# A change to a kernel

A Trainium2 kernel in raw Bass. Each change is traced through the code before it is run; then its result is given, and at the end why.

## The inputs

From the reference program:

~~~python
D_MODEL = 2048
BATCH = 1
SEQ = 512
DEPTH = 1
CHUNK = 64
HEAD_DIM = 64
EPS = 1e-6
MASK_VALUE = -1e30
A_Q_HEADS = 16
A_KV_HEADS = 4
A_GROUP = A_Q_HEADS // A_KV_HEADS
A_WINDOW = 128
A_WINDOW_CHUNKS = A_WINDOW // CHUNK
ROPE_THETA = 500000.0
ROT_DIM = HEAD_DIM // 4
B_HEADS = 16
B_LEFT_CHUNKS = 8
B_BAND = (B_LEFT_CHUNKS + 1) * CHUNK
REL_MIN = -(CHUNK - 1)
REL_MAX = 256
N_REL = REL_MAX - REL_MIN + 1
A_Q_W = A_Q_HEADS * HEAD_DIM
A_KV_W = A_KV_HEADS * HEAD_DIM
B_W = B_HEADS * HEAD_DIM
IN_W = A_Q_W + 2 * A_KV_W + 3 * B_W + 2 * D_MODEL
PEER_HEADS = 8
PEER_KEYS = 128
PEER_EXPERTS = PEER_KEYS * PEER_KEYS
PEER_QDIM = 256
PEER_HALF = PEER_QDIM // 2
PEER_TOPK = 16
TOKEN_BLOCK = 128
kernel_name = "hybrid_swa_sink_chunkrel_peer"
_drawn_inputs = setup_inputs
def setup_inputs(seed: int = 0) -> dict:
    key = jax.random.key(seed)
    ks = jax.random.split(key, 20)
    f32 = jnp.float32
    nrm = lambda k, shape, sc: jax.random.normal(k, shape, f32) * sc
    L = DEPTH
    return {
        'x': nrm(ks[0], (BATCH, SEQ, D_MODEL), 1.0),
        'norm1_gain': 1.0 + nrm(ks[1], (L, D_MODEL), 0.02),
        'w_in': nrm(ks[2], (L, D_MODEL, IN_W), D_MODEL ** -0.5),
        'b_gate': nrm(ks[3], (L, 2 * D_MODEL), 0.02),
        'q_norm_a': 1.0 + nrm(ks[4], (L, HEAD_DIM), 0.02),
        'k_norm_a': 1.0 + nrm(ks[5], (L, HEAD_DIM), 0.02),
        'attn_sinks': nrm(ks[6], (L, A_Q_HEADS), 0.5),
        'q_norm_b': 1.0 + nrm(ks[7], (L, HEAD_DIM), 0.02),
        'k_norm_b': 1.0 + nrm(ks[8], (L, HEAD_DIM), 0.02),
        'rel_bias': nrm(ks[9], (L, B_HEADS, N_REL), 0.1),
        'w_branch_a': nrm(ks[10], (L, A_Q_W, D_MODEL), A_Q_W ** -0.5),
        'w_branch_b': nrm(ks[11], (L, B_W, D_MODEL), B_W ** -0.5),
        'w_out': nrm(ks[12], (L, D_MODEL, D_MODEL), D_MODEL ** -0.5),
        'norm2_gain': 1.0 + nrm(ks[13], (L, D_MODEL), 0.02),
        'peer_w_query': nrm(ks[14], (L, D_MODEL, PEER_HEADS * PEER_QDIM), D_MODEL ** -0.5),
        'peer_sub_keys1': nrm(ks[15], (L, PEER_HEADS, PEER_KEYS, PEER_HALF), PEER_HALF ** -0.5),
        'peer_sub_keys2': nrm(ks[16], (L, PEER_HEADS, PEER_KEYS, PEER_HALF), PEER_HALF ** -0.5),
        'peer_down': nrm(ks[17], (L, PEER_EXPERTS, D_MODEL), D_MODEL ** -0.5),
        'peer_up': nrm(ks[18], (L, PEER_EXPERTS, D_MODEL), PEER_HEADS ** -0.5),
    }
def setup_inputs(seed=0):
    import zlib
    import numpy as np
    out = dict(_drawn_inputs(seed))
    spreads = {}
    factors = {'norm1_gain': 4.901,
     'b_gate': 8.0,
     'q_norm_a': 8.0,
     'k_norm_a': 7.778,
     'attn_sinks': 8.0,
     'q_norm_b': 8.0,
     'k_norm_b': 8.0,
     'rel_bias': 3.658,
     'norm2_gain': 8.0}
    for name, (base, spread) in spreads.items():
        noise = np.random.default_rng([zlib.crc32(name.encode()), seed]).standard_normal(out[name].shape)
        drawn = base * np.exp(spread * noise) if base else spread * noise
        out[name] = __import__('jax').numpy.asarray(drawn.astype(out[name].dtype))
    for name, factor in factors.items():
        out[name] = (out[name] * factor).astype(out[name].dtype)
    return out
~~~

## The kernel

This version passes the check below. Parts that the changes do not touch are left out, as marked.

~~~python
import numpy as np
import concourse.bass as bass
from concourse import mybir
from contextlib import ExitStack
D = 2048
S = 512
P = 128
CT = D // P
TT = S // P
HD = 64
EPS = 1e-6
A_PAIRS = 8
# ... lines 13 to 16 left out
TOPK = 16
KEYS = 128
EXPERT_TILES = 128
# ... lines 20 to 25 left out
B_OUT = B_BRANCH + 16
B_QUERY = B_OUT + 16
# ... lines 28 to 52 stand in the diff
ACT = mybir.ActivationFunctionType
ALU = mybir.AluOpType
# ... lines 55 to 66 left out
def build(nc, x_t, w_stream, small, keys_t, rel_ext, consts, down_rows, up_rows, out):
    ctx = ExitStack()
    with ctx:
        sem = lambda name: ctx.enter_context(nc.semaphore(name))
        K = 1024
        BASE = 16512
        def at(name, kb, cols, dt=F32):
            return nc.alloc_sbuf_tensor_at(name, [P, cols], dt, offset=BASE + int(kb * K))
# ... lines 75 to 77 left out
        cst = at("cst", 48, 4 * 128)
        ident, head_ones, rot_t, ones = (cst[:, 128 * k:128 * k + 128] for k in range(4))
# ... lines 80 to 86 stand in the diff
        s_all = at("s_all", 149, TT * 16 * KEYS)
        gate_buf = at("gate_buf", 149, KEYS * GT)
        e_home = [("w_e0", 0), ("w_e1", 8), ("w_e2", 109), ("w_e3", 40)]
        e_raw = [at(f"{n}_raw", kb, 2048) for n, kb in e_home]
        e_lo = [at(f"{n}_lo", kb, 2048, F32R) for n, kb in e_home]
        e_hi = [at(f"w_e_hi{s}", kb, 2048, F32R) for s, kb in enumerate((16, 32, 24))]
# ... lines 93 to 99 stand in the diff
        act_hi = [[at(f"act_hi{s}_{e}", kb + 1.5 * e, TD, F32R) for e in range(4)] for s, kb in enumerate((173, 85))]
        act_lo = [[at(f"act_lo{s}_{e}", kb, TD, F32R) for e, kb in enumerate(homes)]
# ... lines 102 to 105 left out
        hn_hi, hn_lo = at("hn_hi", 85, CT * S, F32R), at("hn_lo", 117, CT * S, F32R)
# ... lines 107 to 124 left out
        mean2, root2, newt2 = (at(n, 203 + k / 32, TT) for k, n in enumerate(["mean2", "root2", "newt2"]))
        keys = at("keys", 191, 16 * KEYS)
# ... lines 127 to 133 stand in the diff
        top_v = at("top_v", 205, 64)
        top_p, top_a, top_b = (at(n, 205.25 + k / 4, 64, U32) for k, n in enumerate(["top_p", "top_a", "top_b"]))
        top_f = at("top_f", 206, 128)
        tv_sum, tv_rec = at("tv_sum", 206.5, 32), at("tv_rec", 206.625, 32)
# ... lines 138 to 141 left out
        ps = ctx.enter_context(nc.psum_tensor("ps", [P, 8, 512], F32))
        by_row = ps[:, ROWS:ROWS + 4, :].rearrange("p b c -> p (b c)")
        bias_skew = nc.dram_tensor("bias_skew", [16, P * 640], F32).ap()
# ... lines 145 to 151 stand in the diff
        s_cols, s_const = sem("columns_in"), sem("consts_in")
# ... lines 153 to 178 left out
        down_out = sem("down_out_of_psum")
# ... lines 180 to 186 stand in the diff
        gel_out = [sem(f"gelu_stored{s}") for s in range(2)]
        tv_sub, tv_exp, tk_done, tk_tr = sem("top_shifted"), sem("top_exp"), sem("topk_done"), sem("topk_transposed")
        root_ready = sem("h_rstd_columns")
        gthi_ready, idx_ready = sem("gate_hi_ready"), sem("indices_ready")
        oh_ready, g_mm, g_sb, g_dma = sem("one_hots"), sem("gates_mm"), sem("gates_sb"), sem("gates_stored")
        up_in = [sem(f"up_in{s}") for s in range(2)]
        gel_ready, a_mul, a_hi, a_lo = sem("gelu_in_psum"), sem("act_product"), sem("act_hi_ready"), sem("act_lo_ready")
        acc_done, s_out = sem("acc_done"), sem("out_stored")
# ... lines 195 to 200 stand in the diff
        def _(sp):
            def load_x(k):
                sp.dma_start(x_raw[:, 2048 * k:2048 * (k + 1)], x_t[:, 2048 * k:2048 * (k + 1)]).then_inc(s_x[k], 16)
            sp.dma_start(raw[0][:, :], w_stream[0]).then_inc(raw_in[0], 16)
# ... lines 205 to 207 left out
            sp.dma_start(raw[1][:, :], w_stream[1]).then_inc(raw_in[1], 16)
            load_x(3)
            sp.dma_start(cst[:, 0:512], consts[:, 0:512]).then_inc(s_const, 16)
            sp.dma_start(mask_a[:, :], consts[:, 512:768]).then_inc(s_const, 16)
# ... lines 212 to 217 stand in the diff
                    need(sp, lo_ready, 2 * i + s - 1)
                    src = w_stream[2 * i + s] if isinstance(i, int) else w_stream[bass.ds(2 * i + s, 1)].rearrange("a p c -> (a p) c")
                    sp.dma_start(raw[s][:, :], src).then_inc(raw_in[s], 16)
            repeat(sp, B_DOWN // 2, load, 1)
            def load_experts(j):
                b = B_DOWN + j
                if j < 2:
                    sp.wait_ge(hi_ready, b - 1)
                    sp.wait_ge(lo_ready, b - 1)
                else:
                    sp.wait_ge(quarters, 4 * max(B_DOWN, b - 3))
# ... lines 229 to 235 stand in the diff
                sp.wait_ge(acc_done, CT * (GROUPS - 1) + f + 1)
                sp.dma_start(out[:, S * f:S * f + TD], h_dense[:, TD * f:TD * (f + 1)]).then_inc(s_out, 16)
            sp.wait_ge(s_out, 16 * CT + 16)
        @block.gpsimd
        def _(pool):
# ... lines 241 to 245 left out
            def low(j):
                b = B_DOWN + j
# ... lines 248 to 260 stand in the diff
                split(i)
            low(0)
            issued = 0
            for t in range(2 * EXPERT_TILES):
                if t + 1 < 2 * EXPERT_TILES:
                    low(t + 1)
                if t == 1:
# ... lines 268 to 275 stand in the diff
                    issued += 1
        @block.scalar
        def _(act):
            def hi(base, j, i=0, per=4):
# ... lines 280 to 283 left out
                nc.scalar.activation(whi[s][:, :], raw[s][:, :], ACT.Copy).then_inc(hi_ready, 1)
            def take(b, s, dst):
                act.wait_ge(quarters, 4 * b + 4)
                nc.scalar.activation(dst, ps[:, MAIN + s, :], ACT.Copy).then_inc(tile_out, 1)
# ... lines 288 to 295 left out
            def take_v(t, dst):
                act.wait_ge(vt_ready, t + 1)
                nc.scalar.activation(dst, ps[:, AUX, :], ACT.Copy).then_inc(v_sb, 1)
            def take_gate(b, s, slot, gi, stored):
# ... lines 300 to 303 left out
                act.dma_start(dst, g_raw[slot][:, :]).then_inc(g_out[slot], 16)
            def keys_of(kind, s):
                return min(s % 4 + 1, 2 if kind == "A" else 4)
            def step(kind, k, a):
# ... lines 308 to 314 left out
                if k < 8:
                    n, r = keys_of(kind, k) * P, k % 2
                    act.wait_ge(s_sm, 8 * a + k + 1)
                    e = nc.scalar.activation(sc[r][:, 0:n], sc[r][:, 0:n], ACT.Exp, bias=negm[:, r:r + 1],
                                             accum_out=psm[:, r:r + 1])
# ... lines 320 to 480 left out
            for t in range(CT):
# ... lines 482 to 485 left out
                if t % 4 == 3:
                    act.dma_start(h_dense_dram[t // 4].rearrange("p (c t) -> p c t", c=4),
                                  h_by_chunk[:, t - 3:t + 1, 0:TD]).then_inc(h_stored, 16)
            act.dma_start(h_sparse_dram.rearrange("p (c t) -> p c t", c=CT), h_by_chunk[:, :, TD:S]).then_inc(h_stored, 16)
# ... lines 490 to 495 left out
            def query_out(t, r):
                act.wait_ge(quarters, 4 * (B_QUERY + t) + 4)
                need(act, ks_mm, t - 1)
                nc.scalar.activation(q_sb[r][:, :], ps[:, MAIN + r, :], ACT.Copy).then_inc(qsb_ready, 1)
            def queries(i):
                for f in range(4):
# ... lines 502 to 509 left out
                    if isinstance(t, int) and t == CT - 2:
# ... lines 511 to 516 stand in the diff
                                             scale=1.0 / D).then_inc(y02, 1)
            def peer_hi(j):
# ... lines 519 to 521 left out
                nc.scalar.activation(e_hi[j % 3][:, :], e_raw[j % 4][:, :], ACT.Copy).then_inc(hi_ready, 1)
            def scaled_hi(c):
                act.wait_ge(h_scaled, c + 1)
                act.wait_ge(quarters, 4 * (B_DOWN - 1) + (TD * (c + 1) - 1) // (4 * S) + 1)
# ... lines 526 to 546 left out
            def gates_out(n):
# ... lines 548 to 554 left out
                nc.scalar.activation(quad(g_first[:, :]) if q == 0 else in_group(q), quad(ps[:, GB, :]),
                                     ACT.Copy).then_inc(g_sb, 1)
# ... lines 557 to 559 left out
            def load_group(g, s):
                src = gel_dram[g] if isinstance(g, int) else gel_dram[bass.ds(g, 1)].rearrange("a p c -> (a p) c")
                act.dma_start(gel_in[s][:, :], src).then_inc(up_in[s], 16)
                act.dma_start(g_exp[s][:, :].rearrange("p (g c) -> p g c", g=GATE_GROUPS),
                              g_view[:, :, bass.ds(g, 1), :].rearrange("p g k c -> p (g k) c")).then_inc(up_in[s], 16)
            def act_high(n, s, e):
                act.wait_ge(a_mul, n + 1)
                nc.scalar.activation(act_hi[s][e][:, :], ps[:, PROD, 0:TD], ACT.Copy).then_inc(a_hi, 1)
            def gel_copy(n, s, e):
                act.wait_ge(up_in[s], 32 * (n // 8) + 32)
                need(act, a_lo, n)
                nc.scalar.activation(ps[:, PROD, 0:TD], gel_in[s][:, TD * e:TD * (e + 1)], ACT.Copy).then_inc(gel_ready, 1)
            def down(t):
# ... lines 573 to 576 left out
                nc.scalar.activation(gel_all[g % 2][:, TD * e:TD * (e + 1)], ps[:, MAIN + t % 2, 0:TD],
                                     ACT.Gelu).then_inc(down_out, 1)
# ... lines 579 to 584 stand in the diff
                    nc.scalar.activation(tv_all[:, :], tv_all[:, :], ACT.Exp).then_inc(tv_exp, 1)
# ... lines 586 to 611 stand in the diff
            act.dma_start(h_sparse[:, :], h_sparse_dram).then_inc(h3_in, 16)
            def up(i):
                for gg in range(2):
                    g = 2 * i + gg
                    if g + 2 < GROUPS:
                        act.wait_ge(a_lo, 4 * g + 4)
                        load_group(g + 2, gg)
                    more, n = g + 1 < GROUPS, 4 * g + 4
                    for q in range(4):
                        if q == 0 and more:
                            gel_copy(n, 1 - gg, 0)
                        if q == 3 and more:
                            act_high(n + 3, 1 - gg, 3)
                        if EXPERT_TILES + 4 * g + q + 2 < 2 * EXPERT_TILES:
                            peer_hi(EXPERT_TILES + 4 * g + q + 2)
# ... lines 627 to 634 stand in the diff
            for i in range(GROUPS // 2):
                up(i)
        @block.vector
        def _(v):
# ... lines 639 to 652 left out
            def rope(t, src, dst):
# ... lines 654 to 657 left out
                vec.tensor_tensor(dst, dst, rope_t[:, :], ALU.add).then_inc(rope_done, 1)
# ... lines 659 to 843 left out
            def add_square(t):
# ... lines 845 to 847 left out
                vec.tensor_tensor(ss2[:, :], ss2[:, :], sq2[:, :], ALU.add).then_inc(ss2_done, 1)
# ... lines 849 to 878 left out
            vec.scalar_tensor_tensor(out=root2[:, :], in0=newt2[:, :], scalar=1.5, in1=root2[:, :],
                                     op0=ALU.add, op1=ALU.mult).then_inc(root_ready, 1)
            v.drain()
            vec.tensor_tensor(diag[:, :].rearrange("p (i c) -> p i c", i=TT),
                              ident.rearrange("p (o c) -> p o c", o=1).to_broadcast([P, TT, P]),
                              root2[:, :].rearrange("p (i o) -> p i o", o=1).to_broadcast([P, TT, P]),
                              ALU.mult).then_inc(diag_ready, 1)
# ... lines 886 to 891 stand in the diff
                vec.tensor_tensor(hf, hf, rstd_h[:, 0:TD], ALU.mult).then_inc(h_scaled, 1)
# ... lines 893 to 949 left out
            def sparse_indices(first, last):
                part = slice(first, last)
                vec.scalar_tensor_tensor(out=idx3_f[:, part], in0=i1_all[:, P * SPARSE + first:P * SPARSE + last],
                                         scalar=float(KEYS), in1=i2_all[:, P * SPARSE + first:P * SPARSE + last],
# ... lines 954 to 974 stand in the diff
                    top_of_heads(lo, hi, pr)
# ... lines 976 to 994 left out
            for j in range(12, 16):
                dot(j)
# ... lines 997 to 1008 stand in the diff
            v.drain()
# ... lines 1010 to 1015 stand in the diff
            v.wait_ge(gthi_ready, 1)
# ... lines 1017 to 1020 left out
            def one_hots(n):
                r = n % 2
                need(v, g_mm, n - 1)
                for t in range(4):
                    tok = slice(4 * n + t, 4 * n + t + 1)
                    vec.tensor_scalar(oh2[r][:, KEYS * t:KEYS * (t + 1)], key_line, i2_t[:, tok], None, ALU.is_equal)
# ... lines 1027 to 1045 stand in the diff
                vec.tensor_tensor(act_, act_, g_exp[s][:, :].rearrange("p (g k t) -> p g k t", k=4, t=GT)[:, :, e, :],
                                  ALU.mult).then_inc(a_mul, 1)
            def low(n, s, e):
# ... lines 1049 to 1078 stand in the diff
                add_dense(g, 0)
# ... lines 1080 to 1086 stand in the diff
                add_dense(g, 3)
                add_dense(g, 4)
# ... lines 1089 to 1095 stand in the diff
                add_dense(g, 7)
                add_dense(g, 8)
# ... lines 1098 to 1104 stand in the diff
                add_dense(g, 11)
                add_dense(g, 12)
                if more:
                    product(n + 3, s, 3)
                add_dense(g, 13)
# ... lines 1110 to 1116 stand in the diff
                v.drain()
        @block.tensor
        def _(pe):
            mm = nc.tensor.matmul
            def stream(b, s, tiles, extras=None, before=None, width=S):
# ... lines 1122 to 1124 left out
                extras = extras or {}
# ... lines 1126 to 1145 left out
            def sum_heads(t, waits=()):
# ... lines 1147 to 1149 left out
                mm(ps[:, AUX, :], head_ones, sq[:, :], start=True, stop=True).then_inc(ss_ready, 1)
            def rotate(t, norm, src):
                pe.wait_ge(nrm_done, norm + 1)
                mm(ps[:, AUX, :], rot_t, src, start=True, stop=True).then_inc(rot_ready, 1)
# ... lines 1154 to 1173 left out
            def step(kind, G, k, a):
# ... lines 1175 to 1180 left out
                if k < 8:
                    hf, i, ts = where(k)
                    rows = slice(HD * hf, HD * hf + HD)
# ... lines 1184 to 1258 left out
            def spread_rstd():
                pe.wait_ge(diag_ready, 1)
                mm(ps[:, SPREAD, :], ones, diag[:, :], start=True, stop=True).then_inc(rstd2_mm, 1)
            hn = operand(hn_hi, hn_lo)
            pe.wait_ge(keys_in, 16)
            def key_scores(t, r):
                pe.wait_ge(qsb_ready, t + 1)
                need(pe, sall, t - 1)
                for i in range(TT):
# ... lines 1268 to 1277 stand in the diff
                m.then_inc(turned, 1)
            def queries(i):
                for f in range(4):
                    t = 4 * i + f
                    before = (lambda c: (hlo_ready, c + 1)) if isinstance(t, int) and t == 0 else None
# ... lines 1283 to 1288 stand in the diff
            queries(0)
            with pe.Fori(1, 3) as i:
                queries(i)
# ... lines 1292 to 1298 stand in the diff
                pe.wait_ge(tk_done, 1)
                turn_topk(tv_all, GB)
# ... lines 1301 to 1312 left out
            for t in range(EXPERT_TILES):
                extras = {12 + 24 * k: [lambda n=n: gates(n)]
                          for k, n in enumerate(n for n in range(N_GATES) if GATE_TILE[n] == t)}
                if t == 0:
                    extras = {6: [lambda: key_scores(CT - 1, 1)]}
                if t == T_TURN:
                    extras = {24: [turn_values_and_i1]}
                if t == T_TURN + 1:
                    extras = {24: [turn_i2]}
                stream(B_DOWN + t, t % 2, [(MAIN + t % 2, (down_out, t - 1), scaled)], extras,
                       before=(lambda c: (slo_ready, c + 1)) if t == 0 else None, width=TD)
            pe.wait_ge(g_sb, N_GATES)
            def turn_sum():
                pe.wait_ge(acc3_sb, 4)
                for c in range(CT):
                    m = nc.tensor.transpose(ps[:, ROWS + c // 4, P * (c % 4):P * (c % 4) + P],
# ... lines 1329 to 1346 stand in the diff
    rot = HD // 4
    for base in (0, HD):
        for k in range(rot // 2):
# ... lines 1350 to 1355 stand in the diff
    inv = (np.float32(500000.0) ** (-np.arange(0, rot, 2, dtype=np.float32) / np.float32(rot))).astype(np.float32)
    ang = np.arange(S, dtype=np.float32)[None, :] * inv[:, None]
    c[:, 896:1408] = 1.0
    for base in (0, HD):
        for part in (0, rot // 2):
            rows = slice(base + part, base + part + rot // 2)
# ... lines 1362 to 1364 left out
def lay_out(a):
# ... lines 1366 to 1402 left out
    out = dict(x_t=x_t, w_stream=w, small=small, keys_t=keys_t, rel_ext=ext, consts=shape_constants(),
               down_rows=a["peer_down"][0], up_rows=a["peer_up"][0])
# ... lines 1405 to 1415 left out
~~~

## The check

Each version is built for the chip and then run in the instruction-level simulator with its race detector on. The run must end, and the outputs must be finite and agree with the reference within bounds. A version can fail by a data race, a semaphore race, a deadlock, NaN or inf, wrong values, a read of memory that it has not written, or a refusal by the build. The simulator fills memory that was never written with NaN and refuses most reads of bytes that still belong to an earlier tile.

## Change 1, to the kernel above

~~~diff
--- before.py
+++ after.py
@@ -28,25 +28,36 @@
 B_DOWN = B_QUERY + 16
 B_UP = B_DOWN + EXPERT_TILES
 N_BLOCKS = B_UP + 4 * GROUPS
-TD = 384
+XT = 32
+TD = S - P - XT
 SPARSE = TT - 1
-GATE_GROUPS = 12
-GT = TD // GATE_GROUPS
+SPT = P + XT
+COPIES = P // XT
+GT = 32
+GATE_GROUPS = TD // GT
 N_GATES = TD // 4
 PAIRS = HEADS * TOPK
+NX = PAIRS // COPIES
 SLOTS = 4
 T_EXP = 20
 T_TURN = 23
 T_GATES = 26
 GATE_TILE = [T_GATES + 5 * n // 6 for n in range(N_GATES)]
+EARLY_PAIRS = 6 * TOPK
 FIRST_ROWS = 24
-EARLY_PAIRS = 6 * TOPK
 FIRST_USED = [4, 9, 12, 14, 17, 20]
-DOT_TILE = [T_GATES + 5 * j // 6 for j in range(PAIRS - FIRST_ROWS)]
-T_ACT = DOT_TILE[-1] + 1
-ADD_TILE = list(range(T_ACT + 1, EXPERT_TILES - 3))
-ADD_TILE += [EXPERT_TILES + 1 + j for j in range(PAIRS - len(ADD_TILE))]
-T_SPARSE_OUT = ADD_TILE[-1] + 3
+TURN_X = PAIRS
+DOT_X = TURN_X + 1
+ADD_X = DOT_X + NX
+ADD_3 = ADD_X + NX
+N_ITEMS = ADD_3 + PAIRS
+T_ACT = T_GATES + (ADD_X - 1 - FIRST_ROWS) * 18 // 25 + 1
+ITEM_TILE = [T_GATES + (i - FIRST_ROWS) * 18 // 25 if i < ADD_X else T_ACT + 1 + (i - ADD_X) * 3 // 4
+             for i in range(FIRST_ROWS, N_ITEMS)]
+tile_of = lambda i: ITEM_TILE[i - FIRST_ROWS]
+T_FIRST = 112
+T_SUM_X = tile_of(ADD_3 - 1) + 1
+T_SPARSE_OUT = tile_of(N_ITEMS - 1) + 3
 MAIN, AUX, SC, TR, YB = 0, 2, 3, 5, 7
 KS, GB, PROD, SUMS, SPREAD, ROWS = 2, 2, 3, 6, 7, 4
 F32, F32R, U32 = mybir.dt.float32, mybir.dt.float32r, mybir.dt.uint32
@@ -80,7 +91,7 @@
         mask_a = at("mask_a", 51, 256)
         iota = at("iota", 52, 128)
         cols = at("cols", 52.5, N_COLS)
-        qscaled = at("qscaled", 52.875, 2)
+        qscaled = at("qscaled", 52.84375, 2)
         xn_hi, xn_lo = at("xn_hi", 53, CT * S, F32R), at("xn_lo", 85, CT * S, F32R)
         y_hi, y_lo = at("y_hi", 53, CT * S, F32R), at("y_lo", 85, CT * S, F32R)
         h = at("h", 53, CT * S)
@@ -93,7 +104,9 @@
         rows = [at(f"expert_rows{s}", 53 + 8 * s, D) for s in range(SLOTS)]
         sn_hi, sn_lo = at("sn_hi", 85, CT * TD, F32R), at("sn_lo", 117, CT * TD, F32R)
         h_dense = at("h_dense", 149, CT * TD)
-        h_sparse = at("h_sparse", 141, CT * P)
+        h_sparse = at("h_sparse", 129, CT * SPT)
+        acc_x = at("acc_x", 97, D)
+        hn_x = at("hn_x", 181, D)
         oh2 = [at(f"oh2_{s}", 165 + 2 * s, 512) for s in range(2)]
         g_oh = [at(f"g_oh_{s}", 169 + 4 * s, 512) for s in range(2)]
         g_first = at("g_first", 177, 512)
@@ -127,7 +140,12 @@
         q_sb = [at(f"q_sb{s}", 199 + 2 * s, S) for s in range(2)]
         rstd_h = at("rstd_h", 50, S)
         gel_all = [at("gel_all0", 191, 4 * TD), at("gel_all1", 141, 4 * TD)]
-        idx3, idx3_f, act3 = at("idx3", 206.75, PAIRS, U32), at("idx3_f", 207.25, PAIRS), at("act3", 198, PAIRS)
+        idx3, idx3_f, acts = at("idx3", 206.75, PAIRS, U32), at("idx3_f", 207.25, PAIRS), at("acts", 198, PAIRS + NX)
+        fold = at("fold", 52.875, XT)
+        idx_2, idx_x, gate_x = at("idx_2", 197, PAIRS, U32), at("idx_x", 197.5, NX, U32), at("gate_x", 197.75, NX)
+        root_3, root_x = at("root_3", 198.75, 1), at("root_x", 198.8125, 1)
+        gate_3 = at("gate_3", 204.5, PAIRS)
+        of_extra = slice(P - XT, P)
         i1_all, i2_all, tv_all = (at(n, 181 + 2 * k, S) for k, n in enumerate(["i1_all", "i2_all", "tv_all"]))
         cand = at("cand", 187, TT * 256)
         tk_v, tk_i, tk_if = at("tk_v", 203.5, 128), at("tk_i", 204, 128, U32), at("tk_if", 204.5, 128)
@@ -145,7 +163,8 @@
         gate_dram = nc.dram_tensor("gate_dram", [N_GATE, P, S], F32).ap()
         gel_dram = nc.dram_tensor("gel_dram", [GROUPS, P, 4 * TD], F32).ap()
         h_dense_dram = nc.dram_tensor("h_dense_dram", [4, P, 4 * TD], F32).ap()
-        h_sparse_dram = nc.dram_tensor("h_sparse_dram", [P, CT * P], F32).ap()
+        h_sparse_dram = nc.dram_tensor("h_sparse_dram", [P, CT * SPT], F32).ap()
+        hn_x_dram = nc.dram_tensor("hn_x_dram", [P, D], F32).ap()
         g_dram = nc.dram_tensor("g_dram", [GATE_GROUPS, P, KEYS * GT], F32).ap()
         s_x = [sem(f"x_in{k}") for k in range(4)]
         warm = sem("scratch_cleared")
@@ -180,7 +199,10 @@
         expert_in = [sem(f"expert_tile_in{s}") for s in range(4)]
         idx3_ready, row_used = sem("sparse_indices"), sem("expert_row_used")
         row_in = [sem(f"expert_rows_in{s}") for s in range(SLOTS)]
-        pre3_ready, gelu3_ready, act3_ready = sem("sparse_pre_ready"), sem("sparse_gelu_ready"), sem("sparse_act_ready")
+        x_turned, x_sb, x_stored = sem("extra_tokens_turned"), sem("extra_tokens_sb"), sem("extra_tokens_stored")
+        idx2_ready, idx_x_in, gate_x_in, root_x_in = (sem(n) for n in ("extra_indices", "extra_indices_in", "extra_gates_in", "extra_rstd_in"))
+        x_ready, acc_x_sb, fold_in, fold_mm = sem("extra_rows_ready"), sem("extra_sum_sb"), sem("fold_in"), sem("extra_sum_folded")
+        pre3_ready, gelu3_ready = sem("sparse_pre_ready"), sem("sparse_gelu_ready")
         h_in, h3_in = sem("h_dense_in"), sem("h_sparse_in")
         acc3_sb, acc3_tr, h3_done = sem("sparse_sum_sb"), sem("sparse_sum_turned"), sem("sparse_h_done")
         keys_in, qsb_ready, ks_mm, sall = sem("keys_in"), sem("query_sb"), sem("key_scores_mm"), sem("key_scores")
@@ -195,6 +217,8 @@
         block = ctx.enter_context(nc.Block())
         def raw_count(base, j, i, per=4):
             return 16 * ((base + j) // 2 + 1) + 8 * per * i
+        def used_after(item):
+            return item + 1 if item < TURN_X else item
         def skewed(head):
             return bias_skew[head, 127:127 + P * 639].rearrange("(p c) -> p c", c=639)[:, 0:512]
         @block.sync
@@ -212,6 +236,7 @@
             sp.dma_start(iota[:, :], consts[:, 768:896]).then_inc(s_const, 16)
             sp.dma_start(cos[:, :], consts[:, 896:1408]).then_inc(s_const, 16)
             sp.dma_start(sin[:, :], consts[:, 1408:1920]).then_inc(s_const, 16)
+            sp.dma_start(fold[:, :], consts[:, 1920:1920 + XT]).then_inc(fold_in, 16)
             def load(i):
                 for s in range(2):
                     need(sp, hi_ready, 2 * i + s - 1)
@@ -229,7 +254,7 @@
                 sp.dma_start(e_raw[j % 4][:, :], w_stream[b]).then_inc(expert_in[j % 4], 16)
             for j in range(2 * EXPERT_TILES):
                 load_experts(j)
-            sp.wait_ge(h3_done, 4)
+            sp.wait_ge(h3_done, 5)
             by_chunk = lambda t: t.rearrange("p (c t) -> p c t", c=CT)
             sp.dma_start(by_chunk(out)[:, :, TD:S], by_chunk(h_sparse[:, :])).then_inc(s_out, 16)
             for f in range(CT):
@@ -248,13 +273,30 @@
                 pool.wait_ge(hi_ready, b + 1)
                 nc.gpsimd.tensor_tensor(e_lo[j % 4][:, :], e_raw[j % 4][:, :], e_hi[j % 3][:, :].bitcast(F32),
                                         ALU.subtract).then_inc(lo_ready, 1)
-            def gather(j):
-                table, pair, slot = (down_rows, up_rows)[j // PAIRS], j % PAIRS, j % SLOTS
-                if j >= SLOTS:
-                    pool.wait_ge(row_used, j - SLOTS + 1)
-                nc.gpsimd.indirect_dma_start(
-                    rows[slot][:, :], None, table,
-                    bass.IndirectOffsetOnAxis(idx3[:, pair:pair + 1], 0)).then_inc(row_in[slot], 16)
+            def row_free(item):
+                if item >= SLOTS and item - SLOTS == TURN_X:
+                    pool.wait_ge(x_ready, 4)
+                elif item >= SLOTS:
+                    pool.wait_ge(row_used, used_after(item - SLOTS))
+            def gather(item):
+                slot = item % SLOTS
+                row_free(item)
+                if item == TURN_X:
+                    pool.wait_ge(x_stored, 16 * COPIES)
+                    nc.gpsimd.dma_start(rows[slot][:, :], hn_x_dram).then_inc(row_in[slot], 16)
+                    return
+                if item == DOT_X:
+                    pool.wait_ge(idx_x_in, 16 * COPIES)
+                if item < TURN_X:
+                    table, index = down_rows, idx3[:, item:item + 1]
+                elif item < ADD_X:
+                    table, index = down_rows, idx_x[:, item - DOT_X:item - DOT_X + 1]
+                elif item < ADD_3:
+                    table, index = up_rows, idx_x[:, item - ADD_X:item - ADD_X + 1]
+                else:
+                    table, index = up_rows, idx3[:, item - ADD_3:item - ADD_3 + 1]
+                nc.gpsimd.indirect_dma_start(rows[slot][:, :], None, table,
+                                             bass.IndirectOffsetOnAxis(index, 0)).then_inc(row_in[slot], 16)
             pool.wait_ge(lo_ready, 1)
             split(0)
             with pool.Fori(1, B_DOWN // 2) as i:
@@ -268,8 +310,8 @@
                     pool.wait_ge(idx3_ready, 1)
                     pool.wait_ge(slo_ready, CT)
                 used = SLOTS * sum(u + 1 <= t for u in FIRST_USED)
-                used += sum(u + 1 <= t for u in DOT_TILE) + sum(u + 1 <= t for u in ADD_TILE)
-                while t >= 1 and issued < min(used + SLOTS, 2 * PAIRS):
+                used += sum(u + 1 <= t for u in ITEM_TILE)
+                while t >= 1 and issued < min(used + SLOTS, N_ITEMS):
                     if issued == EARLY_PAIRS:
                         pool.wait_ge(idx3_ready, 2)
                     gather(issued)
@@ -511,6 +553,14 @@
                         peer_hi(0)
                     else:
                         hi(B_QUERY, f + 2, i)
+                    if isinstance(t, int) and t == 2:
+                        act.wait_ge(x_turned, 1)
+                        for c in range(4):
+                            nc.scalar.activation(hn_x[0:XT, 512 * c:512 * (c + 1)], ps[0:XT, ROWS + c, :],
+                                                 ACT.Copy).then_inc(x_sb, 1)
+                        act.wait_ge(x_sb, 4)
+                        for r in range(COPIES):
+                            act.dma_start(hn_x_dram[XT * r:XT * (r + 1), :], hn_x[0:XT, :]).then_inc(x_stored, 16)
                     if isinstance(t, int) and t == 0:
                         act.wait_ge(ss2_mm, 1)
                         nc.scalar.activation(root2[:, :], ps[:, SUMS, 0:TT], ACT.Sqrt, bias=cols[:, C_EPS:C_EPS + 1],
@@ -579,6 +629,21 @@
                 if e == 3:
                     act.wait_ge(down_out, t + 1)
                     act.dma_start(gel_dram[g], gel_all[g % 2][:, :]).then_inc(gel_out[g % 2], 16)
+            def copies_of_extra():
+                act.wait_ge(tk_done, 1)
+                act.wait_ge(idx2_ready, 1)
+                for r in range(COPIES):
+                    to, part = slice(XT * r, XT * (r + 1)), slice(NX * r, NX * (r + 1))
+                    of_two = slice(P * (SPARSE - 1) + NX * r, P * (SPARSE - 1) + NX * (r + 1))
+                    act.dma_start(idx_x[to, :], idx_2[of_extra, part]).then_inc(idx_x_in, 16)
+                    act.dma_start(gate_x[to, :], tv_all[of_extra, of_two]).then_inc(gate_x_in, 16)
+                    act.dma_start(root_x[to, :], root2[of_extra, SPARSE - 1:SPARSE]).then_inc(root_x_in, 16)
+            def extra_rows():
+                act.wait_ge(row_used, PAIRS)
+                act.wait_ge(row_in[TURN_X % SLOTS], 16 * (TURN_X // SLOTS + 1))
+                for c in range(4):
+                    nc.scalar.activation(ps[:, ROWS + c, :], rows[TURN_X % SLOTS][:, 512 * c:512 * (c + 1)],
+                                         ACT.Copy).then_inc(x_ready, 1)
             for t in range(EXPERT_TILES):
                 if t == T_EXP:
                     act.wait_ge(tv_sub, 1)
@@ -586,26 +651,31 @@
                 if t == T_TURN + 1:
                     act.wait_ge(tk_tr, 1)
                     nc.scalar.activation(gt[:, :], ps[:, GB, 0:TD], ACT.Copy).then_inc(gthi_ready, 1)
-                if T_ACT + 5 < t <= T_ACT + 9:
-                    act_high(t - T_ACT - 6, 0, t - T_ACT - 6)
+                if T_FIRST + 3 < t <= T_FIRST + 7:
+                    act_high(t - T_FIRST - 4, 0, t - T_FIRST - 4)
+                if t == T_TURN + 2:
+                    copies_of_extra()
+                if t == tile_of(TURN_X) + 1:
+                    extra_rows()
                 if t == T_ACT:
                     act.wait_ge(pre3_ready, 1)
-                    nc.scalar.activation(act3[:, :], act3[:, :], ACT.Gelu).then_inc(gelu3_ready, 1)
+                    nc.scalar.activation(acts[:, :], acts[:, :], ACT.Gelu).then_inc(gelu3_ready, 1)
                 peer_hi(t + 2)
                 for n in range(N_GATES):
                     if GATE_TILE[n] == t:
                         gates_out(n)
                 down(t)
-                if t == T_ACT + 2:
+                if t == T_FIRST:
                     act.wait_ge(g_dma, 16 * GATE_GROUPS)
                     act.wait_ge(idx_ready, 2)
-                    act.wait_ge(act3_ready, 1)
+                    act.wait_ge(gate_x_in, 16 * COPIES)
+                    act.wait_ge(root_x_in, 16 * COPIES)
                     act.wait_ge(gel_out[0], 16)
                     load_group(0, 0)
                     for c in range(4):
                         act.dma_start(h_dense[:, 4 * TD * c:4 * TD * (c + 1)], h_dense_dram[c]).then_inc(h_in, 16)
-                if T_ACT + 4 < t <= T_ACT + 8:
-                    gel_copy(t - T_ACT - 5, 0, t - T_ACT - 5)
+                if T_FIRST + 2 < t <= T_FIRST + 6:
+                    gel_copy(t - T_FIRST - 3, 0, t - T_FIRST - 3)
             for s in range(2):
                 act.wait_ge(gel_out[s], 16 * (GROUPS // 2))
             load_group(1, 1)
@@ -627,8 +697,13 @@
                         if q < 3 and more:
                             act_high(n + q, 1 - gg, q)
                             gel_copy(n + q + 1, 1 - gg, q + 1)
+                        if EXPERT_TILES + 4 * g + q == T_SUM_X:
+                            act.wait_ge(row_used, used_after(ADD_3 - 1))
+                            for c in range(4):
+                                nc.scalar.activation(acc_x[:, 512 * c:512 * (c + 1)], ps[:, ROWS + c, :],
+                                                     ACT.Copy).then_inc(acc_x_sb, 1)
                         if EXPERT_TILES + 4 * g + q == T_SPARSE_OUT - 2:
-                            act.wait_ge(row_used, 2 * PAIRS)
+                            act.wait_ge(row_used, used_after(N_ITEMS - 1))
                             for c in range(4):
                                 nc.scalar.activation(rows[0][:, 512 * c:512 * (c + 1)], ps[:, ROWS + c, :],
                                                      ACT.Copy).then_inc(acc3_sb, 1)
@@ -886,6 +961,7 @@
             v.wait_ge(rstd2_mm, 1)
             vec.tensor_scalar(rstd_h[:, :], ps[:, SPREAD, :], 1.0, None, ALU.mult).then_inc(rstd_h_ready, 1)
             v.drain()
+            v.wait_ge(x_stored, 16 * COPIES)
             v.wait_ge(h_stored, 80)
             for c in range(CT):
                 hf = h[:, S * c:S * c + TD]
@@ -954,21 +1030,34 @@
                                          op0=ALU.mult, op1=ALU.add)
                 v.drain()
                 vec.tensor_copy(idx3[:, part], idx3_f[:, part]).then_inc(idx3_ready, 1)
-            def dot(j):
-                v.wait_ge(row_in[j % SLOTS], 16 * (j // SLOTS + 1))
-                row = rows[j % SLOTS][:, :]
+            def row_of(item):
+                v.wait_ge(row_in[item % SLOTS], 16 * (item // SLOTS + 1))
+                return rows[item % SLOTS][:, :]
+            def dot(item):
+                if item == DOT_X:
+                    v.wait_ge(x_ready, 4)
+                col = item if item < PAIRS else PAIRS + item - DOT_X
+                row = row_of(item)
                 vec.scalar_tensor_tensor(out=row, in0=row, scalar=1.0, in1=by_row, op0=ALU.mult, op1=ALU.mult,
-                                         accum_out=act3[:, j:j + 1]).then_inc(row_used, 1)
-            def add_row(j):
-                n = PAIRS + j
-                v.wait_ge(row_in[n % SLOTS], 16 * (n // SLOTS + 1))
-                row = rows[n % SLOTS][:, :]
-                v.drain()
-                if j == 0:
-                    vec.tensor_scalar(by_row, row, act3[:, 0:1], None, ALU.mult).then_inc(row_used, 1)
+                                         accum_out=acts[:, col:col + 1]).then_inc(row_used, 1)
+            def add_row(item):
+                if item == ADD_3:
+                    v.wait_ge(acc_x_sb, 4)
+                col = item - ADD_3 if item >= ADD_3 else PAIRS + item - ADD_X
+                row = row_of(item)
+                v.drain()
+                if item in (ADD_X, ADD_3):
+                    vec.tensor_scalar(by_row, row, acts[:, col:col + 1], None, ALU.mult).then_inc(row_used, 1)
                 else:
-                    vec.scalar_tensor_tensor(out=by_row, in0=row, scalar=act3[:, j:j + 1], in1=by_row,
+                    vec.scalar_tensor_tensor(out=by_row, in0=row, scalar=acts[:, col:col + 1], in1=by_row,
                                              op0=ALU.mult, op1=ALU.add).then_inc(row_used, 1)
+            def rows_of_tile(t):
+                for i in range(FIRST_ROWS, N_ITEMS):
+                    if tile_of(i) == t and i != TURN_X:
+                        if i < ADD_X:
+                            dot(i)
+                        else:
+                            add_row(i)
             sparse = slice(P * SPARSE, P * SPARSE + P)
             for pr in range(2):
                 for lo, hi in ((SPARSE - 1, SPARSE), (0, 1)):
@@ -997,12 +1086,18 @@
             pick_of_heads(0, 1, 3)
             for j in range(16, 20):
                 dot(j)
+            two = slice(P * (SPARSE - 1), P * SPARSE)
+            vec.scalar_tensor_tensor(out=idx3_f[:, :], in0=i1_all[:, two], scalar=float(KEYS), in1=i2_all[:, two],
+                                     op0=ALU.mult, op1=ALU.add)
+            v.drain()
+            vec.tensor_copy(idx_2[:, :], idx3_f[:, :]).then_inc(idx2_ready, 1)
+            vec.tensor_copy(root_3[:, :], root2[:, SPARSE:SPARSE + 1])
             per_head = lambda t: t[:, :].rearrange("p (u k) -> p u k", k=TOPK)
             one_each = lambda t: t[:, :].rearrange("p (u o) -> p u o", o=1).to_broadcast([P, TT * HEADS, TOPK])
             vec.tensor_copy(tv_sum[:, :], per_head(tv_all)[:, :, 0])
             v.drain()
             vec.tensor_tensor(per_head(tv_all), per_head(tv_all), one_each(tv_sum), ALU.subtract).then_inc(tv_sub, 1)
-            for j in range(FIRST_ROWS - SLOTS, FIRST_ROWS):
+            for j in range(20, FIRST_ROWS):
                 dot(j)
             v.wait_ge(tv_exp, 1)
             vec.reduce_sum(tv_sum[:, :], per_head(tv_all), AX)
@@ -1010,6 +1105,8 @@
             vec.reciprocal(tv_rec[:, :], tv_sum[:, :])
             v.drain()
             vec.tensor_tensor(per_head(tv_all), per_head(tv_all), one_each(tv_rec), ALU.mult).then_inc(tk_done, 1)
+            v.drain()
+            vec.tensor_copy(gate_3[:, :], tv_all[:, sparse])
             v.wait_ge(tk_tr, 3)
             vec.tensor_copy(i1_t[:, :], ps[:, GB + 1, 0:TD])
             vec.tensor_copy(i2_t[:, :], ps[:, GB, 0:TD]).then_inc(idx_ready, 1)
@@ -1027,19 +1124,6 @@
                     e = vec.tensor_scalar(g_oh[r][:, KEYS * t:KEYS * (t + 1)], key_line, i1_t[:, tok], gt[:, tok],
                                           ALU.is_equal, ALU.mult)
                 e.then_inc(oh_ready, 1)
-            for t in range(T_GATES, T_ACT):
-                for n in range(N_GATES):
-                    if GATE_TILE[n] == t:
-                        one_hots(n)
-                        if n == N_GATES - 1:
-                            vec.memset(tv_sum[:, :], 0.0).then_inc(idx_ready, 1)
-                for j in range(FIRST_ROWS, PAIRS):
-                    if DOT_TILE[j - FIRST_ROWS] == t:
-                        dot(j)
-            v.drain()
-            vec.tensor_scalar(act3[:, :], act3[:, :], root2[:, SPARSE:SPARSE + 1], None, ALU.mult).then_inc(pre3_ready, 1)
-            v.wait_ge(gelu3_ready, 1)
-            vec.tensor_tensor(act3[:, :], act3[:, :], tv_all[:, sparse], ALU.mult).then_inc(act3_ready, 1)
             def product(n, s, e):
                 v.wait_ge(gel_ready, n + 1)
                 act_ = ps[:, PROD, 0:TD].rearrange("p (g t) -> p g t", g=GATE_GROUPS)
@@ -1049,30 +1133,46 @@
                 v.wait_ge(a_hi, n + 1)
                 vec.tensor_tensor(act_lo[s][e][:, :], ps[:, PROD, 0:TD], act_hi[s][e][:, :].bitcast(F32),
                                   ALU.subtract).then_inc(a_lo, 1)
-            for j in range(PAIRS):
-                if ADD_TILE[j] < EXPERT_TILES:
-                    add_row(j)
-                k = ADD_TILE[j] - T_ACT - 5
+            def sparse_acts():
+                v.wait_ge(root_x_in, 16 * COPIES)
+                v.wait_ge(gate_x_in, 16 * COPIES)
+                v.drain()
+                vec.tensor_scalar(acts[:, PAIRS:], acts[:, PAIRS:], root_x[:, :], None, ALU.mult)
+                vec.tensor_scalar(acts[:, 0:PAIRS], acts[:, 0:PAIRS], root_3[:, :], None, ALU.mult).then_inc(pre3_ready, 1)
+                v.wait_ge(gelu3_ready, 1)
+                vec.tensor_tensor(acts[:, PAIRS:], acts[:, PAIRS:], gate_x[:, :], ALU.mult)
+                vec.tensor_tensor(acts[:, 0:PAIRS], acts[:, 0:PAIRS], gate_3[:, :], ALU.mult)
+            for t in range(T_GATES, EXPERT_TILES):
+                for n in range(N_GATES):
+                    if GATE_TILE[n] == t:
+                        one_hots(n)
+                        if n == N_GATES - 1:
+                            vec.memset(tv_sum[:, :], 0.0).then_inc(idx_ready, 1)
+                k = t - T_FIRST - 3
                 if 0 < k <= 4:
                     low(k - 1, 0, k - 1)
                 if 0 <= k < 4:
                     product(k, 0, k)
+                if t == T_ACT:
+                    sparse_acts()
+                rows_of_tile(t)
             def add_dense(g, f):
                 if g == 0 and f == 0:
                     v.wait_ge(h_in, 64)
                 v.wait_ge(quarters, 4 * B_UP + CT * g + f + 1)
                 hf = h_dense[:, TD * f:TD * (f + 1)]
                 vec.tensor_tensor(hf, ps[:, (CT * g + f + 2) % 3, 0:TD], hf, ALU.add).then_inc(acc_done, 1)
-            def add_rows_of(t):
-                for j in range(PAIRS):
-                    if ADD_TILE[j] == t:
-                        add_row(j)
             def add_sparse():
                 v.wait_ge(h3_in, 16)
+                by_chunk = h_sparse[:, :].rearrange("p (c t) -> p c t", c=CT)
                 for k in range(4):
                     v.wait_ge(acc3_tr, k + 1)
-                    part = h_sparse[:, 512 * k:512 * (k + 1)]
-                    vec.tensor_tensor(part, ps[:, ROWS + k, :], part, ALU.add).then_inc(h3_done, 1)
+                    part = by_chunk[:, 4 * k:4 * k + 4, XT:SPT]
+                    vec.tensor_tensor(part, ps[:, ROWS + k, :].rearrange("p (c t) -> p c t", c=4), part,
+                                      ALU.add).then_inc(h3_done, 1)
+                v.wait_ge(fold_mm, 1)
+                part = by_chunk[:, :, 0:XT]
+                vec.tensor_tensor(part, ps[:, ROWS, :].rearrange("p (c t) -> p c t", c=CT), part, ALU.add).then_inc(h3_done, 1)
             for g in range(GROUPS):
                 s, n, t = 1 - g % 2, 4 * g + 4, EXPERT_TILES + 4 * g
                 more = g + 1 < GROUPS
@@ -1080,7 +1180,7 @@
                 if more:
                     product(n, s, 0)
                 add_dense(g, 1)
-                add_rows_of(t)
+                rows_of_tile(t)
                 add_dense(g, 2)
                 if more:
                     low(n, s, 0)
@@ -1089,7 +1189,7 @@
                 if more:
                     product(n + 1, s, 1)
                 add_dense(g, 5)
-                add_rows_of(t + 1)
+                rows_of_tile(t + 1)
                 add_dense(g, 6)
                 if more:
                     low(n + 1, s, 1)
@@ -1098,7 +1198,7 @@
                 if more:
                     product(n + 2, s, 2)
                 add_dense(g, 9)
-                add_rows_of(t + 2)
+                rows_of_tile(t + 2)
                 add_dense(g, 10)
                 if more:
                     low(n + 2, s, 2)
@@ -1110,7 +1210,7 @@
                 if more:
                     low(n + 3, s, 3)
                 add_dense(g, 14)
-                add_rows_of(t + 3)
+                rows_of_tile(t + 3)
                 add_dense(g, 15)
                 if t <= T_SPARSE_OUT < t + 4:
                     add_sparse()
@@ -1268,10 +1368,18 @@
                     m = mm(ps[:, KS + r, P * i:P * (i + 1)], q_sb[r][:, P * i:P * (i + 1)],
                            keys[:, bass.ds(KEYS * t, KEYS)], start=True, stop=True)
                 m.then_inc(ks_mm, 1)
-            def turn_sparse():
+            def turn_extra():
                 pe.wait_ge(rstd_h_ready, 1)
                 for c in range(CT):
-                    tok = slice(S * c + TD, S * c + S)
+                    tok = slice(S * c + TD, S * c + TD + XT)
+                    to = ps[0:XT, ROWS + c // 4, P * (c % 4):P * (c % 4) + P]
+                    mm(to, hn_hi[:, tok].bitcast(F32), ident, start=True, stop=False)
+                    m = mm(to, hn_lo[:, tok].bitcast(F32), ident, start=False, stop=True)
+                m.then_inc(x_turned, 1)
+            def turn_sparse():
+                pe.wait_ge(x_sb, 4)
+                for c in range(CT):
+                    tok = slice(S * c + P * SPARSE, S * c + S)
                     to = ps[:, ROWS + c // 4, P * (c % 4):P * (c % 4) + P]
                     mm(to, hn_hi[:, tok].bitcast(F32), ident, start=True, stop=False)
                     m = mm(to, hn_lo[:, tok].bitcast(F32), ident, start=False, stop=True)
@@ -1283,6 +1391,8 @@
                     last = {} if isinstance(t, int) and t == 0 else {24: [lambda t=t, f=f: key_scores(t - 1, (f + 1) % 2)]}
                     if isinstance(t, int) and t == 1:
                         last = {12: [sum_h], 24: last[24], 40: [spread_rstd]}
+                    if isinstance(t, int) and t == 2:
+                        last = {12: [turn_extra], 24: last[24]}
                     if isinstance(t, int) and t == CT - 1:
                         turn_sparse()
                     stream(B_QUERY + t, f % 2, [(MAIN + f % 2, (qsb_ready, t - 1), hn)], last, before)
@@ -1292,7 +1402,7 @@
             queries(3)
             scaled = operand(sn_hi, sn_lo, w=TD)
             def turn_topk(src, bank):
-                for i in range(TD // P):
+                for i in range(SPARSE):
                     m = nc.tensor.transpose(ps[:, bank, P * i:P * (i + 1)], src[:, P * i:P * (i + 1)], ident)
                 m.then_inc(tk_tr, 1)
             def turn_values_and_i1():
@@ -1329,18 +1439,26 @@
                                             rows[0][:, P * c:P * (c + 1)], ident)
                     if c % 4 == 3:
                         m.then_inc(acc3_tr, 1)
+            def fold_extra():
+                pe.wait_ge(fold_in, 16)
+                pe.wait_ge(h3_done, 1)
+                for c in range(CT):
+                    m = mm(ps[:, ROWS, XT * c:XT * (c + 1)], acc_x[:, P * c:P * (c + 1)], fold[:, :], start=True, stop=True)
+                m.then_inc(fold_mm, 1)
             for g in range(GROUPS):
                 rhs = [(hi_[:, :], lo_[:, :]) for hi_, lo_ in zip(act_hi[g % 2], act_lo[g % 2])]
                 pe.wait_ge(a_lo, 4 * g + 4)
                 for q in range(4):
                     t = 4 * g + q
                     extras = {24: [turn_sum]} if EXPERT_TILES + t == T_SPARSE_OUT else None
+                    if EXPERT_TILES + t == T_SPARSE_OUT + 1:
+                        extras = {24: [fold_extra]}
                     free = lambda n: (acc_done, n - 2) if n > 2 else (down_out, EXPERT_TILES) if n else None
                     stream(B_UP + t, t % 2, [((n + 2) % 3, free(n), rhs) for n in range(4 * t, 4 * t + 4)],
                            extras, width=TD)
 _INS = ["x_t", "w_stream", "small", "keys_t", "rel_ext", "consts", "down_rows", "up_rows"]
 def shape_constants():
-    c = np.zeros((P, 1920), np.float32)
+    c = np.zeros((P, 1920 + XT), np.float32)
     p = np.arange(P)
     c[:, 0:128] = np.eye(P)
     c[:, 128:256] = (p[:, None] // HD == p[None, :] // HD)
@@ -1350,6 +1468,7 @@
             c[base + k + rot // 2, 256 + base + k] = -1.0
             c[base + k, 256 + base + k + rot // 2] = 1.0
     c[:, 384:512] = 1.0
+    c[:, 1920:] = (p[:, None] % XT == np.arange(XT)[None, :])
     q, k = p[:, None] // HD, np.arange(256)[None, :] // HD
     c[:, 512:768] = np.where((k == q + 2) | (k == q + 1), 0.0, -1e30)
     c[:, 768:896] = p[None, :]
~~~

### Trace

**Step 1, the hunks in order.**
- Constants: `TD` 384 to 352, with `XT=32`, `SPT=160`, `COPIES=4`, `NX=32` and one list of gather items. From these, `TURN_X=128`, `DOT_X=129`, `ADD_X=161`, `ADD_3=193`, `N_ITEMS=321`.
- SBUF: `qscaled` and `h_sparse` move; `acc_x`, `hn_x`, `fold`, `idx_2`, `idx_x`, `gate_x`, `root_3`, `root_x`, `gate_3` are new; `acts` grows to 160 columns.
- DRAM gets `hn_x_dram`. New semaphores include `x_turned`, `x_sb`, `x_stored`, `x_ready`, `acc_x_sb`, `fold_mm`.
- Sync: loads `fold`; waits `h3_done` 5.
- GpSimd: gathers run over items; item 128 is a plain DMA.
- Scalar: stores `hn_x`, copies the extra tokens' indices and gates, fills `ROWS`, and later saves `ps[ROWS..]` to `acc_x`.
- Vector: waits `x_stored`; `dot`/`add_row` by item; `sparse_acts`; adds from the fold.
- Tensor: `turn_extra`, `fold_extra`. Constants gain 32 columns.

**Step 2, tile numbers.** `T_ACT` = 26 + 136*18//25 + 1 = 26 + 97 + 1 = 124. Item 161 is in tile 125. Item 192 is in 125 + 93//4 = 148, so `T_SUM_X` = 149. Item 193 is in 125 + 96//4 = 149. Item 320 is in 125 + 477//4 = 244, so `T_SPARSE_OUT` = 247. Item 128 is in 26 + 74 = 100, and `extra_rows` is at tile 101.

**Step 3, `hn_x`.** It covers 181 to 189 KiB, over `i1_all`, `i2_all`, `tv_all` and part of `cand`. Could Vector's top-k write there while the four stores still read? `v.wait_ge(x_stored, 16 * COPIES)` stands before the scaling, so Vector's code from there on is ordered after the stores. Could that wait starve Tensor? `turn_extra` runs at tile 2, position 12, and needs `rstd_h_ready`, which Vector raises before the wait. `key_scores(0)` precedes it with `need(pe, sall, -1)`. That circle stays open.

**Step 4, PSUM of the transposes.** `turn_extra` writes banks 4 to 7, partitions 0 to 31. Banks 6 and 7 were `SUMS` and `SPREAD`, both read on the path to `rstd_h_ready`. `turn_sparse` waits `x_sb` 4, so Scalar's reads end first. The PSUM page says `start` clears a whole bank's bits over the written quadrants; each pair here finishes before the next starts, so no open sum is lost.

**Step 5, small buffers.** `fold` takes 128 bytes, 52.875 to 53; `qscaled` ends below it. Whether `cols` reaches 52.84375 depends on `N_COLS`, which is not printed. `acts` is 640 bytes, 198 to 198.625, below `root_3` at 198.75. `idx_2` ends at 197.5, where `idx_x` starts. `gel_all0` ends at 196.5. `gate_3` lies on `tk_if`, written after the picks. No printed overlap is live.

**Step 6, row counters.** `row_used` skips item 128. `used_after(192)` = 192 and `used_after(320)` = 320, both equal to the increments made by then. Item 132 reuses slot 0 and waits `x_ready` 4. `extra_rows` waits `row_used` 128, and items through 127 lie in tiles up to 100; item 129 in tile 101 waits `x_ready`. Scalar needs nothing from Vector's tile 101 for it, so it passes.

**Step 7, fold placement.** Does `fold_extra`, waiting `h3_done` 1, block Tensor before Vector reaches `add_sparse`? Tile 247 is group 29, q 3; `fold_extra` is group 30, q 0, position 24. Outputs before that position need at most `acc_done` 480, which `add_dense(29, 15)` supplies before `add_sparse`. Group 30's `a_lo` is also complete within group 29. This ordering works, taking the 48 steps of a tile as output by output; `stream` itself is partly left out.

**Step 8, the saved extra sum at tile 149.** 149 = 128 + 4*5 + 1, so Scalar meets it in `up` with g = 5, q = 1. There `n` = 24 and `more` is true. Scalar's order at q = 1 is:
- `peer_hi(151)`
- `act_high(25, ...)`, waiting `a_mul` 26
- `gel_copy(26, ...)`, with `need(act, a_lo, 26)`
- only then `act.wait_ge(row_used, 192)` and the four copies raising `acc_x_sb` to 4.

Vector's order in group 5, t = 148, is:
- `add_dense(g, 4)`, `product(25, s, 1)`, `add_dense(g, 5)`
- `rows_of_tile(149)`
- `add_dense(g, 6)`, `low(25, s, 1)`.

`rows_of_tile(149)` contains item 193, since `tile_of(193)` is 149. In `add_row`, `if item == ADD_3: v.wait_ge(acc_x_sb, 4)`.

Can Scalar reach its copies? `a_mul` 26 comes from `product(25)`, so `act_high(25)` runs. `gel_copy(26)` wants `a_lo` 26, meaning lows 0 to 25. `low(25)` is on Vector's queue behind item 193. Item 193 waits `acc_x_sb` 4, which Scalar raises only after `gel_copy(26)`. Each waits for the other.

**Step 9, testing the cycle.** `need` is defined in left-out lines; could it wait for less than its argument? `need(v, g_mm, n - 1)` guards a two-slot buffer and `need(sp, hi_ready, 2 * i + s - 1)` another; both are right only as waits for at least that count. With one `PROD` bank, `gel_copy(n)` must follow `low(n - 1)`, so count n is the natural meaning. Could another engine raise either semaphore? `acc_x_sb` has one `then_inc`, in `up`; the printed `a_lo` increment is only in Vector's `low`. Could Scalar run ahead? The PSUM page calls the ScalarE and VectorE queues strict FIFO, and the waits stand in each engine's program. The cycle holds on every schedule.

**Step 10, is the point reached?** In groups 0 to 4 the rows of tiles 128 to 147 wait only on gathers. Gathers need freed slots, which earlier items give. Group 0's products at tiles 115 to 118 alternate gel, product, high, low with Vector's `low(k-1)` before `product(k)`. In group 5, tile 148's items finish and give `row_used` 192. So the stall is met at tile 149.

**Step 11, the rest.** `acc_x` at 97 to 105 lies over `sn_hi`, but is written after all down tiles; `h_sparse` at 129 lies over `sn_lo` and is loaded after `gel_out`. The homes of `gel_in` and `g_exp` are left out. `fold_extra` sums partitions equal modulo 32, which matches the four copies.

**Step 12, weighing.** The cycle between `gel_copy(26)` on Scalar and item 193 on Vector is certain from the printed order, with `need` read as a count. A race or a layout clash would rest on unprinted lines. The forecast is a hang in group 5 of the up phase.

Verdict before the run: it deadlocks (chance of passing: 5 in 100).

### Result

The version deadlocked.

~~~text
DeadlockException: Deadlock detected!
simulate(): machine quiescent with 45 timeline(s) still parked — deadlock:
  core 0 I-1916: parked on SemWait { wait: SyncWait { sync_type: semaphore, id: 177, ant_name: Some("expert_row_used"), wait_mode: sem_ge_imm, wait_value: Some(193), wait_reg: None }, receive_overhead_ns: 8 }
  core 0 I-23371: parked on SemWait { wait: SyncWait { sync_type: semaphore, id: 223, ant_name: Some("acc_done"), wait_mode: sem_ge_imm, wait_value: Some(87), wait_reg: None }, receive_overhead_ns: 29 }
~~~

## Trying a fix

Step 8 found this cycle. The parked `expert_row_used` 193 is likely GpSimd's reuse wait for item 197; `acc_done` 87 fits Tensor after Vector's 86 dense adds. Both lie behind item 193. The `acc_x` copies must precede `gel_copy(26)`, since item 192 already permits them.

~~~diff
--- before.py
+++ after.py
@@ -695,7 +695,4 @@
                         if EXPERT_TILES + 4 * g + q + 2 < 2 * EXPERT_TILES:
                             peer_hi(EXPERT_TILES + 4 * g + q + 2)
-                        if q < 3 and more:
-                            act_high(n + q, 1 - gg, q)
-                            gel_copy(n + q + 1, 1 - gg, q + 1)
                         if EXPERT_TILES + 4 * g + q == T_SUM_X:
                             act.wait_ge(row_used, used_after(ADD_3 - 1))
@@ -703,4 +700,7 @@
                                 nc.scalar.activation(acc_x[:, 512 * c:512 * (c + 1)], ps[:, ROWS + c, :],
                                                      ACT.Copy).then_inc(acc_x_sb, 1)
+                        if q < 3 and more:
+                            act_high(n + q, 1 - gg, q)
+                            gel_copy(n + q + 1, 1 - gg, q + 1)
                         if EXPERT_TILES + 4 * g + q == T_SPARSE_OUT - 2:
                             act.wait_ge(row_used, used_after(N_ITEMS - 1))
~~~

Item 192 belongs to tile 148, ahead of `product(25)` and item 193 on Vector, so the moved wait can be met and the copies release item 193. Counts and buffers stay unchanged. The final copies at tile 245 hold up no Vector row, and the fold's order holds. The remaining risk is the first real use of `acc_x` at 97 KiB and of `h_sparse` at 129 KiB, beside homes that are not printed. Chance of passing: 79 in 100.

The patched version passed the check.

The run confirms that the reordered block ends the deadlock and that the check finds nothing behind it; the patched version was not run on a chip. The patch cures the fault and keeps the whole change. `act_high(25)` and `gel_copy(26)` now queue behind the `row_used` 192 wait and four copies. The later copies into `rows[0]` need no mending, since Vector needs them first in `add_sparse`.

## Why change 1 failed

The rule is that an engine's waits are met in its program order, so a release must not stand behind a wait for work queued after the released one. It comes from the code's in-order programs and the PSUM page's strict FIFO queues. Before the change, `add_row` waited for no Scalar copy of a sum: `by_row` held one sum, and its copies were needed first in `add_sparse`, after the group's lows. A chip would hang too (not run).

The trace in hindsight. The forecast was right, and by the real cause. Step 8 decided it, and step 9 tested the cycle; the deciding points of both hold.

The result agrees with step 10: `row_used` reached 192 and no further.

Step 9 rested on the left-out `need`, inferred from its uses; the deadlock supports that reading. Steps 5, 7 and 11 left `N_COLS`, `stream` and the homes of `gel_in` and `g_exp` open. The patched version keeps those lines and passes the simulator, which settles nothing about the chip. No run showed a second fault.

To carry over. When a copy that releases one engine is placed inside another engine's pipelined loop, write both in-order programs for that trip. Check that no wait ahead of the copy needs work queued behind the wait it releases.
